# A change to a kernel

A Trainium2 kernel in raw Bass. Each change is traced through the code before it is run; then its result is given, and at the end why.

## The inputs

From the reference program:

~~~python
D_MODEL = 1024
BATCH = 1
SEQ = 512
DEPTH = 1
N_META = 16
D_MIX = D_MODEL
HEAD_DIM = 64
D_ATTN = D_MIX // 2
N_ATTN_HEADS = D_ATTN // HEAD_DIM
D_CONV = D_MIX - D_ATTN
N_CONV_GROUPS = D_CONV // HEAD_DIM
CONV_WIDTH = 3
D_FF = 4 * D_MODEL
Q_BLOCK = 128
EPS = 1e-5
NEG_INF = -1e30
D_IN_PROJ = 3 * D_ATTN + N_ATTN_HEADS + 3 * D_CONV
DEPTH_2 = 2
N_A_LAYERS = DEPTH_2 // 2
N_B_LAYERS = DEPTH_2 - N_A_LAYERS
PLE_DIM = 256
SSM_DIM = D_MODEL
SSM_GROUP_DIM = 16
SSM_GROUPS = SSM_DIM // SSM_GROUP_DIM
SSM_STATE = 64
SSM_CHUNK = 128
N_HEADS = 8
REL_BUCKETS = 32
REL_MAX_EXACT = REL_BUCKETS // 2
REL_MAX_DIST = 128
D_FF_2 = 2816
NEG_INF_2 = -1e30
EPS_2 = 1e-6
_drawn_inputs = setup_inputs
def setup_inputs(seed=0):
    out = dict(first_inputs(seed))
    for name, value in second_inputs(seed + 1).items():
        if name != "x":
            out[name + "_2"] = value
    return out
def setup_inputs(seed=0):
    import zlib
    import numpy as np
    out = dict(_drawn_inputs(seed))
    spreads = {}
    factors = {'out_norm_g': 3.296,
     'norm_mlp_g': 3.592,
     'ssm_norm_2': 5.74,
     'ssm_lambda_re_2': 64.0,
     'k_norm_2': 5.32,
     'attn_norm_2': 4.479,
     'q_norm_2': 3.967,
     'lambda_q1_2': 3.354,
     'lambda_k1_2': 6.48,
     'lambda_k2_2': 7.095,
     'ffn_conv_b_2': 2.773,
     'ple_norm_2': 5.587,
     'subln_2': 3.409}
    for name, (base, spread) in spreads.items():
        noise = np.random.default_rng([zlib.crc32(name.encode()), seed]).standard_normal(out[name].shape)
        drawn = base * np.exp(spread * noise) if base else spread * noise
        out[name] = __import__('jax').numpy.asarray(drawn.astype(out[name].dtype))
    for name, factor in factors.items():
        out[name] = (out[name] * factor).astype(out[name].dtype)
    return out
~~~

## The kernel

This version passes the check below. Parts that the changes do not touch are left out, as marked.

~~~python
from contextlib import ExitStack
import numpy as np
import concourse.bass as bass
from concourse import mybir
F32 = mybir.dt.float32
F32R = mybir.dt.float32r
BF16 = mybir.dt.bfloat16
ACT = mybir.ActivationFunctionType
ALU = mybir.AluOpType
AX_X = mybir.AxisListType.X
P = 128
D = 1024
KT = D // P
SEQ = 512
META = 16
TOK = META + SEQ
HALF = TOK // 2
HD = 64
FFT = 22
FFG = [8, 8, 6]
# ... lines 21 to 29 left out
U_SSM = 96
# ... lines 31 to 39 left out
def column_map():
    at, cols = 0, {}
# ... lines 42 to 48 left out
        cols[name] = at
# ... lines 50 to 52 left out
class Unit:
    def __init__(self, c, i=0, step=4):
        self.c, self.i, self.step = c, i, step
    def n(self, k=0):
        return self.c + k + self.step * self.i
    def ahead(self, k):
        return Unit(self.c + k, self.i, self.step)
    @property
    def slot(self):
        return self.c % 4
    @property
    def round(self):
        return self.c // 2 + self.step // 2 * self.i
class Count:
    def __init__(self, sem):
        self.sem, self.base, self.i, self.rate = sem, 0, 0, 0
    def did(self, ins):
        ins.then_inc(self.sem, 1)
        self.base += 1
        return self.base + self.rate * self.i
# ... lines 73 to 80 left out
def ge(eng, sem, value):
    if not (isinstance(value, int) and value <= 0):
        eng.wait_ge(sem, value)
def one(t, k):
    return t[:, bass.ds(k, 1), :] if not isinstance(k, int) else t[:, k:k + 1, :]
def program(nc, A, out):
    with ExitStack() as ctx:
        build(nc, A, out, ctx)
def build(nc, A, out, ctx):
    def sb(name, shape, dt=F32, c=ctx):
        return c.enter_context(nc.sbuf_tensor(name, shape, dt))
    def sem(name):
        return ctx.enter_context(nc.semaphore(name))
    h = sb("h", [P, KT, TOK])
    with ExitStack() as c:
        a_hi = sb("a_hi", [P, KT, SEQ], F32R, c)
# ... lines 97 to 103 stand in the diff
        vs = sb("vs", [P, 2, TOK], F32, c)
        vp = sb("vp", [P, 2, 4, 2, P], F32, c)
# ... lines 106 to 108 left out
    with ExitStack() as c:
# ... lines 110 to 113 left out
    pw_up = sb("pw_up", [P, 3, 32, 5])
    pw_dn = sb("pw_dn", [P, 2, 32, 4])
# ... lines 116 to 119 left out
    ones = sb("ones", [P, P])
    ones_e = sb("ones_e", [P, P])
# ... lines 122 to 126 left out
    eps5 = sb("eps5", [P, 1])
    eps6 = sb("eps6", [P, 1])
    eps_o = sb("eps_o", [P, 1])
    eps_f = sb("eps_f", [P, 1])
# ... lines 131 to 134 left out
    rt = sb("rt", [P, TOK])
    rstd = sb("rstd", [P, TOK])
    sq = sb("sq", [P, 2, TOK])
    t0 = sb("t0", [P, 2, TOK])
    t1 = sb("t1", [P, 2, TOK])
    t2 = sb("t2", [P, 2, TOK])
    small = sb("small", [P, 4, 8])
    with ExitStack() as c:
# ... lines 143 to 155 stand in the diff
    sb("region_x", [P, 2 * KT * TOK])
    with ExitStack() as c:
# ... lines 158 to 166 left out
    with ExitStack() as c:
        e_r = sb("e_r", [P, 32, P], F32, c)
        e_i = sb("e_i", [P, 32, P], F32, c)
        c_raw = sb("c_raw", [P, 2, 32, 16], F32, c)
        bb = sb("bb", [P, 2, 32, 16], F32, c)
        with ExitStack() as cc:
            b_in_ = sb("b_in_", [P, 2, 32, 16], F32, cc)
            ctmp = sb("ctmp", [P, 4, SEQ], F32, cc)
        with ExitStack() as cc:
            v_b0 = sb("v_b0", [P, 2, 4, 4, 2, 16], F32, cc)
# ... lines 177 to 182 stand in the diff
        q2 = sb("q2", [P, 8, SEQ], F32, c)
        k2 = sb("k2", [P, 8, SEQ], F32, c)
        v2 = sb("v2", [P, 8, SEQ], F32, c)
        spread2 = sb("spread2", [16, KT * P], F32, c)
        with ExitStack() as cc:
            bias0 = sb("bias0", [P, SEQ], F32, cc)
        tab = sb("tab", [8, 640], F32, c)
    with ExitStack() as c:
        with ExitStack() as cc:
            pp = sb("pp", [P, 8, SEQ], F32, cc)
        a2_hi = sb("a2_hi", [P, KT, SEQ], F32R, c)
        a2_lo = sb("a2_lo", [P, KT, SEQ], F32R, c)
# ... lines 195 to 201 stand in the diff
    consts_in = sem("consts_in")
    first_in = sem("first_in")
# ... lines 204 to 206 left out
    lo_ok = sem("lo_ok")
    unit_mm = sem("unit_mm")
    unit_ev = sem("unit_ev")
# ... lines 210 to 213 left out
    stat_mm = sem("stat_mm")
    xhi_ok = sem("xhi_ok")
    xlo_ok = sem("xlo_ok")
    rt_ok = sem("rt_ok")
# ... lines 218 to 255 left out
    ut_a = sem("ut_a")
    ut_p = sem("ut_p")
    par_v = sem("par_v")
    par_a = sem("par_a")
    bc_in = sem("bc_in")
    den_ok = sem("den_ok")
# ... lines 262 to 270 stand in the diff
    tl_ok = sem("tl_ok")
    v_mm = sem("v_mm")
    v_ev = sem("v_ev")
    xs_ok = sem("xs_ok")
    y_mm = sem("y_mm")
    ys_ok = sem("ys_ok")
    ge_ok = sem("ge_ok")
    g_hi = sem("g_hi")
    g_lo = sem("g_lo")
# ... lines 280 to 303 left out
    REAL = slice(META, TOK)
# ... lines 305 to 309 left out
    def fence(e, k):
        e.drain().then_inc(fence_at, 1)
        e.wait_ge(fence_at, 4 * k)
    def load_unit(e, u):
        if not (isinstance(u.i, int) and u.n() < 2):
            e.wait_ge(lo_ok, u.n(-1))
        n = u.n()
        src = A["wstream"][bass.ds(n * P, P), :] if not isinstance(n, int) else A["wstream"][n * P:n * P + P, :]
        e.dma_start(raw[:, u.c % 2, :], src).then_inc(raw_in[u.c % 2], 16)
    def split_hi(e, u):
        e.wait_ge(raw_in[u.c % 2], 16 * (u.round + 1))
        if not (isinstance(u.i, int) and u.n() < 4):
            e.wait_ge(unit_mm, u.n(-3))
        e.activation(w_hi[:, u.slot, :], raw[:, u.c % 2, :], ACT.Copy).then_inc(hi_ok, 1)
    def split_lo(e, u):
        e.wait_ge(hi_ok, u.n(1))
        e.tensor_tensor(w_lo[:, u.slot, :], raw[:, u.c % 2, :], w_hi[:, u.slot, :], ALU.subtract)\
            .then_inc(lo_ok, 1)
    def split_ahead(e, u, split):
        if not (isinstance(u.i, int) and u.n() + 2 >= NU):
            split(e, u.ahead(2))
    def products(e, u, bank, hi, lo, k0=0, kt=KT, w0=0, ready=None):
        for k in range(kt):
            w = slice((w0 + k) * P, (w0 + k + 1) * P)
            if ready:
                ready(e, k)
            for n, (wt, x) in enumerate(((w_hi, hi), (w_hi, lo), (w_lo, hi))):
                last = e.matmul(ps[:, bank, :], wt[:, u.slot, w], x[:, k0 + k, 0:SEQ],
                                start=(k == 0 and n == 0), stop=(k == kt - 1 and n == 2))
        return last
    def unit_pe(e, u, hi, lo, ready=None, kt=KT):
# ... lines 341 to 350 stand in the diff
        return SQUARES[n] + (2 * m + (n == 2) if n in (2, 3) else m) + 1
    def sum_no(n, m):
        return SUMS[n] + (2 * (m - 1) + (n == 2) if n in (2, 3) else m - 1)
    def first_stat_pe(e, m):
        e.wait_ge(sq_ok, m + 1)
        for half in range(2):
            last = e.matmul(ps[:, 4 + half, 0:HALF], ones[:, :], sq[:, m % 2, half * HALF:half * HALF + HALF],
                            start=(m == 0), stop=(m == KT - 1))
        last.then_inc(stat_mm, 1)
    def square_act(e, n, m, scale=1.0):
        src = h[:, m, REAL]
        if m == 0:
            e.wait_ge(stat_mm, 7 + STEP[n] if n != 2 else 7 + STEP[1])
            e.activation(SUM_AT[n], src, ACT.Square, scale=scale).then_inc(sq_ok, 1)
        else:
            k = sum_no(n, m)
            ge(e, sum_ok, k - 1)
            e.activation(sq[:, k % 2, 0:SEQ], src, ACT.Square, scale=scale).then_inc(sq_ok, 1)
    def sum_pool(e, n, m):
# ... lines 370 to 372 left out
            e.wait_ge(sq_ok, square_no(n, 0))
        ge(e, sum_ok, k)
# ... lines 375 to 385 stand in the diff
        e.activation(hi[:, m, 0:cols], src, ACT.Copy, scale=scale).then_inc(xhi_ok, 1)
    def x_dve(e, xn, m, gain, cols=SEQ, hi=x_hi, lo=x_lo):
        src = h[:, m, TOK - cols:TOK]
        scale = vec(gain, m) if gain else gain_fs[:, m:m + 1]
        e.wait_ge(xhi_ok, 8 * xn + m + 1)
        e.scalar_tensor_tensor(lo[:, m, 0:cols], src, scale, hi[:, m, 0:cols], ALU.mult,
                               ALU.subtract).then_inc(xlo_ok, 1)
    def root_act(e, n, eps, cols=SEQ):
        e.wait_ge(stat_mm, 8 + STEP[n])
        ge(e, rstd_ok, STEP[n])
# ... lines 396 to 402 stand in the diff
        to = rstd_f[:, :] if n == 2 else rstd[:, 0:cols]
        e.reciprocal(to, rt[:, 0:cols]).then_inc(rstd_ok, 1)
        e.wait_ge(rstd_ok, STEP[n] + 1)
    roots = t2[0:16, 0, 0:SEQ]
# ... lines 407 to 432 left out
    def head_scale(e, k, y, gain, to=None):
# ... lines 434 to 436 left out
        to = t0[:, k % 2, 0:SEQ] if to is None else to
        e.scalar_tensor_tensor(to, y, gain, ps[:, 6 + k % 2, :], ALU.mult, ALU.mult).then_inc(hn_y, 1)
# ... lines 439 to 447 left out
    def wide_pe(e, u):
# ... lines 449 to 452 left out
        for k in range(KT):
# ... lines 454 to 458 left out
            for n, (wt, x) in enumerate(((w_hi, x_hi), (w_hi, x_lo), (w_lo, x_hi))):
                for half in range(2):
                    last = e.matmul(ps[:, b + half, 0:HALF], wt[:, u.slot, w],
# ... lines 462 to 468 left out
    def f_pe(e):
        e.wait_ge(wflo_ok, 1)
        for k in range(KT):
            for n, (wt, x) in enumerate(((wf_hi, x_hi), (wf_hi, x_lo), (wf_lo, x_hi))):
                for half in range(2):
                    last = e.matmul(ps[0:8, 6 + half, 0:HALF], wt[:, k, :], x[:, k, half * HALF:(half + 1) * HALF],
# ... lines 475 to 517 left out
    def tile_of(t, k, cols=slice(None), rows=slice(None)):
# ... lines 519 to 564 left out
    def scores1_pe(e, g):
# ... lines 566 to 574 left out
        N = (qt + 1) * P
# ... lines 576 to 609 left out
    def attention1_dve(e):
# ... lines 611 to 615 left out
        def normalise(g):
            qt, sl = g % 8 // 2, g % 2
            N = META + (qt + 1) * P
# ... lines 619 to 637 left out
    def attention1_act(e):
        def exps(g):
# ... lines 640 to 643 left out
            N = META + (qt + 1) * P
            e.activation(t0[:, sl, 0:N], scores_flat(sl)[:, SEQ - META:SEQ + (qt + 1) * P], ACT.Exp,
                         bias=small[:, 1, sl:sl + 1], accum_out=small[:, 2, sl:sl + 1]).then_inc(exp_ok, 1)
        def turned(g):
            qt, sl = g % 8 // 2, g % 2
            N = (qt + 1) * P
# ... lines 650 to 662 left out
    def relu2_dve(e, u, s):
        e.wait_ge(unit_mm, u.n(1))
        k = s % 2
        e.tensor_tensor(t0[:, k, 0:SEQ], ps[:, u.slot, :], rstd[:, 0:SEQ], ALU.mult).then_inc(unit_ev, 1)
        ge(e, alo_ok, 8 * u.i + s - 1)
        e.wait_ge(unit_ev, u.n(1))
        e.scalar_tensor_tensor(t1[:, k, 0:SEQ], t0[:, k, 0:SEQ], 0.0, t0[:, k, 0:SEQ], ALU.max, ALU.mult)\
            .then_inc(ay_ok, 1)
    def hidden_hi(e, n, m):
        e.wait_ge(ay_ok, n + 1)
        e.activation(a_hi[:, m, :], t1[:, m % 2, 0:SEQ], ACT.Copy).then_inc(ahi_ok, 1)
# ... lines 674 to 676 left out
    def add_dve(e, u, m, final=False):
        e.wait_ge(unit_mm, u.n(1))
        e.wait_ge(unit_ev, u.n())
        i = e.tensor_tensor(h[:, m, REAL], h[:, m, REAL], ps[:, u.slot, :], ALU.add)
        i.then_inc(unit_ev, 1)
    def units(e, u0, trips, body, first=0, cycle=4, counts=None, rate=0):
        for i in range(first):
            for s in range(cycle):
                body(Unit(u0 + s, i, cycle), s)
        if trips > first:
            with e.Fori(first, trips) as i:
                if counts:
                    counts.loop(i, rate, first)
                for s in range(cycle):
                    body(Unit(u0 + s, i, cycle), s)
# ... lines 692 to 701 stand in the diff
        br, bi = b
        ta, tb, tc, td = tmp
        n.did(e.tensor_tensor(ta, ar, br, ALU.mult))
        n.did(e.tensor_tensor(tb, ai, bi, ALU.mult))
        n.did(e.tensor_tensor(tc, ar, bi, ALU.mult))
        k = n.did(e.tensor_tensor(td, ai, br, ALU.mult))
        e.wait_ge(n.sem, k)
        n.did(e.tensor_tensor(out_r, ta, tb, ALU.subtract if sign > 0 else ALU.add))
        k = n.did(e.tensor_tensor(out_i, tc, td, ALU.add if sign > 0 else ALU.subtract))
        e.wait_ge(n.sem, k)
    S = lambda k: state[:, k, :]
    T4 = lambda w: [t[:, s, 0:w] for t in (t0, t1) for s in range(2)]
    V_DT, V_MAG, V_TH, V_K, V_R, V_SH, V_SIN, V_COS, V_AR, V_AI, V_FR, V_FI, V_M4, V_T, V_W, V_Z = range(16)
# ... lines 715 to 717 left out
    def system_pool(e):
        lr = vecs[:, COL["lam_re"]:COL["lam_re"] + 32]
        li = vecs[:, COL["lam_im"]:COL["lam_im"] + 32]
        def do(ins):
            e.wait_ge(pool_did, pool.did(ins))
# ... lines 723 to 728 left out
        e.tensor_tensor(S(V_T), S(V_T), S(V_W), ALU.add).then_inc(den_ok, 1)
# ... lines 730 to 772 left out
    def tables_pool(e):
        small4 = [S(k) for k in (V_TH, V_K, V_R, V_SH)]
        def do(ins):
            e.wait_ge(pool_did, pool.did(ins))
# ... lines 777 to 801 left out
        e.memset(v_b0[:, :, :, :, :, :], 0.0).then_inc(pads_ok, 1)
        e.memset(c_p0[:, :, :, :, :, :], 0.0).then_inc(pads_ok, 1)
        e.wait_ge(pads_ok, 2)
    def unit_length(e, r, i, s, w):
        def do(ins):
            e.wait_ge(pool_did, pool.did(ins))
        do(e.tensor_tensor(s, r, r, ALU.mult))
        do(e.tensor_tensor(w, i, i, ALU.mult))
        do(e.tensor_tensor(s, s, w, ALU.add))
        do(e.tensor_scalar(s, s, -0.5, 1.5, ALU.mult, ALU.add))
# ... lines 812 to 822 stand in the diff
            im = 2 if n == 5 else 1
            def do(ins):
                e.wait_ge(pool_did, pool.did(ins))
            do(e.tensor_tensor(w[0], x[0], y[0], ALU.mult))
# ... lines 827 to 849 stand in the diff
                last = e.matmul(ps[0:32, 6, q * P:(q + 1) * P], V_B[b][:, k, q, 3, :, :].rearrange("p g c -> p (g c)"),
# ... lines 851 to 871 stand in the diff
        last.then_inc(y_mm, 1)
    def mixer_front_act(e, m):
        e.wait_ge(vb_mm, m + 1)
        ge(e, v_mm, m)
# ... lines 876 to 885 stand in the diff
        for q in range(4):
            for j in range(4):
                dst = sq[32 * q:32 * q + 32, m % 2, 0:SEQ].rearrange("p (c j) -> p j c", j=4)[:, j, :]
# ... lines 889 to 918 stand in the diff
    def glu_act(e, u, m):
        e.wait_ge(unit_mm, u.n(2))
        e.activation(t0[:, m % 2, 0:SEQ], ps[:, (u.slot + 1) % 4, :], ACT.Sigmoid).then_inc(sig_ok, 1)
    def glu_dve(e, u, m):
        e.wait_ge(sig_ok, m + 1)
        e.tensor_tensor(t1[:, m % 2, 0:SEQ], ps[:, u.slot, :], t0[:, m % 2, 0:SEQ], ALU.mult).then_inc(unit_ev, 1)
        e.wait_ge(unit_ev, u.n(1))
        e.tensor_tensor(h[:, m, REAL], h[:, m, REAL], t1[:, m % 2, 0:SEQ], ALU.add).then_inc(unit_ev, 1)
# ... lines 927 to 931 left out
    def up_act(e, layer, g, p0, u, s, norm=None):
# ... lines 933 to 943 left out
        e.wait_ge(unit_ev, u.n(1))
# ... lines 945 to 949 left out
        if s % 2 == 0:
            e.wait_ge(cg_ok, G + 1)
            e.activation(t2[:, k, 0:SEQ], t1[:, 0, 0:SEQ], ACT.Gelu_apprx_tanh).then_inc(gel_ok, 1)
# ... lines 953 to 991 left out
    def ffn(e, who, layer, u0, n):
        gain = f"ple_norm{layer}"
        u = u0
        for kind, g, p0, p1 in FFN_ORDER:
# ... lines 996 to 1019 left out
            else:
                last = g == len(FFG) - 1
                for m in range(KT):
# ... lines 1023 to 1034 left out
                    else:
                        hi, lo = hidden(g)
                        ready = (lambda e, k: e.wait_ge(alo_ok, A0 + pair_n(layer, 8 * g) + k + 1)) if m == 0 else None
# ... lines 1038 to 1048 left out
    def side_projection(e, who, layer, u0):
# ... lines 1050 to 1058 left out
        else:
            e.wait_ge(plo_ok, layer + 1)
            for s in range(2):
# ... lines 1062 to 1064 left out
                for q in range(4):
                    last = products(e, u, q, p_hi, p_lo, kt=2, w0=2 * q)
                last.then_inc(unit_mm, 1)
            e.wait_ge(unit_ev, u0 + 2)
    def side(e, who, layer, u0, n, after=None, lag=0):
# ... lines 1070 to 1107 left out
    def normed(e, who, u0, b, store, gain, hi, lo, ready=None, norm=None, also=None):
# ... lines 1109 to 1157 left out
        to, of = (turned(q_hi, m), tiles4(q2, m)) if b == 2 else (k_hi[:, m, :], k2[:, m, :])
# ... lines 1159 to 1170 left out
        src = bass.AP(scratch.tensor, scratch.offset + p * 640 + 1, [[1, P], [1, SEQ]])
        e.dma_start((bias0, bias1)[p % 2][:, :], src).then_inc(b_in[p % 2], 16)
    ST = (t0, t1, t2)
    def attention2(e, who):
# ... lines 1175 to 1179 left out
        def pe_scores(g):
            p, qt, sl = g // 4, g % 4, g % 2
            N = (qt + 1) * P
            if g >= 2:
                e.wait_ge(nb_ok, 32 + 2 * (g - 1))
            for n, (a, b) in enumerate(((q_hi, k_hi), (q_hi, k_lo), (q_lo, k_hi))):
                for c in range(2):
                    r = slice(HD * c, HD * c + HD)
                    last = e.matmul(ps[:, 2 * sl + c, 0:N], a[r, p, qt * P:(qt + 1) * P], b[r, p, 0:N],
                                    start=(n == 0), stop=(n == 2))
            last.then_inc(s_mm, 1)
        def pe_turn(g):
# ... lines 1192 to 1194 left out
            for j in range(qt + 1):
                last = e.matmul(ps[:, 4 + sl, j * P:(j + 1) * P], ST[g % 3][:, 0, j * P:(j + 1) * P], flip[:, :],
                                start=True, stop=True)
            last.then_inc(pt_mm, 1)
        def pe_pv(g):
# ... lines 1200 to 1203 left out
            for j in range(qt + 1):
                last = e.matmul(ps[:, 6 + p % 2, qt * P:(qt + 1) * P], vtok[:, p % 2, j, :], pt2[:, sl, j, :],
                                start=(j == 0), stop=(j == qt))
            last.then_inc(pv_mm, 1)
        def dve_top(g):
            p, qt, sl = g // 4, g % 4, g % 2
            N = (qt + 1) * P
# ... lines 1211 to 1219 left out
        def dve_mix(g):
            N = (g % 4 + 1) * P
# ... lines 1222 to 1234 left out
        def act_exp(g):
            N = (g % 4 + 1) * P
# ... lines 1237 to 1246 left out
        def act_turn(g):
            qt, sl = g % 4, g % 2
            N = (qt + 1) * P
# ... lines 1250 to 1304 left out
    def _(e):
        e.memset(eps5[:, :], 1e-5).then_inc(consts_ok, 1)
        e.memset(eps6[:, :], 1e-6).then_inc(consts_ok, 1)
        e.memset(eps_o[:, :], 1e-6 / (1.0 - LAM) ** 2).then_inc(consts_ok, 1)
        e.memset(eps_f[:, :], 1e-11).then_inc(consts_ok, 1)
        e.memset(ones_e[:, :], 1e-6).then_inc(consts_ok, 1)
# ... lines 1311 to 1329 left out
        e.wait_ge(unit_ev, 12)
        e.wait_ge(f_ok, 3)
        stage1_pool(e, 0)
        fence(e, 1)
        stage1_pool(e, 1)
        fence(e, 2)
        e.wait_ge(hn_lo, 8)
        e.dma_start(b_in_[:, :, :, :], A["ssm_bc"][:, 0:2, :, :]).then_inc(bc_in, 16)
        e.dma_start(c_raw[:, :, :, :], A["ssm_bc"][:, 2:4, :, :]).then_inc(bc_in, 16)
# ... lines 1339 to 1362 stand in the diff
            for m in range(1, KT):
                sum_pool(e, n, m)
# ... lines 1365 to 1368 left out
        e.wait_ge(tab_out, 16)
        bias_load(e, 0)
# ... lines 1371 to 1380 stand in the diff
            for m in range(1, KT):
                sum_pool(e, n, m)
    @block.scalar
    def _(e):
        e.wait_ge(first_in, 32)
        for m in range(KT):
            e.wait_ge(h_in[m // 2], 16)
            x_act(e, 0, m, "norm_mix", TOK)
            if m in (1, 3):
                split_hi(e, Unit(m // 2))
        e.wait_ge(consts_in, 16 * 7)
        e.wait_ge(consts_ok, 8)
        root_act(e, 0, eps5, TOK)
        e.activation(wf_hi[:, :, :], wf[:, :, :], ACT.Copy).then_inc(wf_ok, 1)
        e.activation(ident_b[:, :], ident[:, :], ACT.Copy).then_inc(wf_ok, 1)
        e.activation(mask_b[:, :], mask[:, :], ACT.Copy).then_inc(wf_ok, 1)
# ... lines 1397 to 1401 left out
        e.activation(S(V_COS), S(V_R), ACT.Sin, scale=0.5).then_inc(par_a, 1)
# ... lines 1403 to 1415 left out
        for m in range(KT):
            u = Unit(U_OUT1 + m)
            split_ahead(e, u, split_hi)
            e.wait_ge(unit_ev, u.n(1))
# ... lines 1420 to 1427 left out
        units(e, U_FF, 3, ff, first=1, cycle=16)
        for s in range(16):
            u = Unit(U_FF + 48 + s)
            split_ahead(e, u, split_hi)
            if s < 8:
                hidden_hi(e, 24 + s, s)
            else:
                m = s - 8
                e.wait_ge(unit_ev, u.n(1))
                if m == 0:
                    e.wait_ge(gain_ok, 1)
# ... lines 1439 to 1464 stand in the diff
            split_ahead(e, u.ahead(1), split_hi)
            glu_act(e, u, m)
            e.wait_ge(unit_ev, u.n(2))
# ... lines 1468 to 1474 left out
        def kv_form(m):
            if m == 0:
                e.wait_ge(unit_mm, U_Q)
            x_act(e, 6, m, "kv_norm")
        side(e, "act", 0, U_GATEA, 5, attn_form, 2)
        normed(e, "act", U_Q, 1, q2, None, None, None, norm=6, also=kv_form)
        e.wait_ge(lam_mm, 1)
# ... lines 1482 to 1490 stand in the diff
            if m == 8:
                head_root(e, 3, P * (1 - LAM) ** 2, eps_o)
        for m in range(8):
            head_hi(e, 24 + m, m)
        for m in range(KT):
            u = Unit(U_WO + m)
            split_ahead(e, u, split_hi)
            e.wait_ge(unit_ev, u.n(1))
# ... lines 1499 to 1503 left out
    def _(e):
# ... lines 1505 to 1526 left out
        units(e, U_CU, 2, conv, counts=dve, rate=10)
# ... lines 1528 to 1555 left out
        units(e, U_FF, 3, ff, first=1, cycle=16)
        e.wait_ge(gain_ok, 2)
        for s in range(16):
            ff(Unit(U_FF + s, 3, 16), s)
            if s > 8:
                x_dve(e, 2, s - 9, None)
        x_dve(e, 2, KT - 1, None)
        def final_form(m):
# ... lines 1564 to 1601 stand in the diff
            split_ahead(e, u.ahead(1), split_lo)
            glu_dve(e, u, m)
# ... lines 1604 to 1606 left out
        n = dve.did(e.memset(t0[:, :, 0:2], 0.0))
# ... lines 1608 to 1619 left out
        e.wait_ge(lam_a, 1)
        n = dve.did(e.tensor_tensor(small[:, 2, 0:1], small[:, 1, 1:2], small[:, 1, 0:1], ALU.subtract))
# ... lines 1622 to 1630 stand in the diff
                head_scale(e, 24 + m, v2[:, m, :], vec("subln"))
            if m:
                head_lo(e, 24 + m - 1, m - 1)
        for m in range(KT):
            u = Unit(U_WO + m)
            split_ahead(e, u, split_lo)
# ... lines 1637 to 1640 left out
        n = dve.did(e.memset(t0[:, :, 0:2], 0.0))
# ... lines 1642 to 1645 left out
    def _(e):
# ... lines 1647 to 1659 left out
        e.wait_ge(unit_ev, U_OUT1)
        for m in range(KT):
            ready = (lambda e, k: e.wait_ge(hn_lo, k + 1)) if m == 0 else None
            unit_pe(e, Unit(U_OUT1 + m), a_hi, a_lo, ready)
        def ff(u, s):
            ready = None
            if s == 0 and isinstance(u.i, int) and u.i == 0:
                ready = lambda e, k: e.wait_ge(xlo_ok, 8 + k + 1)
            if s == 8:
                ready = lambda e, k: e.wait_ge(alo_ok, 8 * u.i + k + 1)
            if s < 8:
                unit_pe(e, u, x_hi, x_lo, ready)
            else:
                unit_pe(e, u, a_hi, a_lo, ready)
            if s == 0 and isinstance(u.i, int) and u.i == 0:
                stat_pe(e, 1)
# ... lines 1676 to 1699 stand in the diff
        ffn(e, "pe", 0, U_FFNA, 5)
        side(e, "pe", 0, U_GATEA, 5)
        normed(e, "pe", U_Q, 1, None, None, a_hi, a_lo, lambda e, k: e.wait_ge(xlo_ok, 40 + k + 1), norm=6)
        e.wait_ge(lam_v, 1)
        e.matmul(ps[:, 7, 0:2], ones[:, :], small[:, 0, 0:2], start=True, stop=True).then_inc(lam_mm, 1)
        e.wait_ge(lam_a, 1)
        e.wait_ge(tab_in, 32)
        e.matmul(ps[0:8, 6, :], rel[:, :], onehot[:, 0:SEQ], start=True, stop=True)
# ... lines 1708 to 1716 stand in the diff
            head_spread(e, 24 + m)
        for m in range(KT):
            ready = (lambda e, k: e.wait_ge(hn_lo, 8 + k + 1)) if m == 0 else None
            unit_pe(e, Unit(U_WO + m), a_hi, a_lo, ready)
        ffn(e, "pe", 1, U_FFNB, 8)
        side(e, "pe", 1, U_GATEB, 8)
def lay_out(x):
    f = np.float32
    def cols(v, parts=P):
# ... lines 1726 to 1768 left out
        for kind, g, p0, p1 in FFN_ORDER:
# ... lines 1770 to 1810 left out
def kernel(**inputs):
# ... lines 1812 to 1815 left out
    A = {n: nc.dram_tensor(f"in_{n}", a.shape, mybir.dt.from_np(a.dtype), kind="ExternalInput").ap()
# ... lines 1817 to 1821 left out
~~~

## The check

Each version is built for the chip and then run in the instruction-level simulator with its race detector on. The run must end, and the outputs must be finite and agree with the reference within bounds. A version can fail by a data race, a semaphore race, a deadlock, NaN or inf, wrong values, a read of memory that it has not written, or a refusal by the build. The simulator fills memory that was never written with NaN and refuses most reads of bytes that still belong to an earlier tile.

## Change 1, to the kernel above

~~~diff
--- before.py
+++ after.py
@@ -97,7 +97,6 @@
         a_lo = sb("a_lo", [P, KT, SEQ], F32R, c)
     with ExitStack() as c:
         u_t = sb("u_t", [P, 32, P], F32, c)
-        rstd_f = sb("rstd_f", [P, SEQ], F32, c)
     with ExitStack() as c:
         qs = sb("qs", [P, 2, 2, SEQ], F32, c)
         ks = sb("ks", [P, 2, TOK], F32, c)
@@ -143,13 +142,6 @@
         x_hi = sb("x_hi", [P, KT, TOK], F32R, c)
         x_lo = sb("x_lo", [P, KT, TOK], F32R, c)
     with ExitStack() as c:
-        v_b1 = sb("v_b1", [P, 2, 4, 4, 2, 16], F32, c)
-        c_p1 = sb("c_p1", [P, 2, 4, 5, 2, 16], F32, c)
-        c_p2 = sb("c_p2", [P, 2, 4, 5, 2, 16], F32, c)
-        v_l = sb("v_l", [P, 2, 4, P], F32, c)
-        t_l = sb("t_l", [P, 4, P], F32, c)
-        x_s = sb("x_s", [P, 2, 4, P + 1], F32, c)
-    with ExitStack() as c:
         vtok = sb("vtok", [P, 2, 4, P], F32, c)
         pt2 = sb("pt2", [P, 2, 4, P], F32, c)
         bias1 = sb("bias1", [P, SEQ], F32, c)
@@ -177,6 +169,15 @@
             c_p0 = sb("c_p0", [P, 2, 4, 5, 2, 16], F32, cc)
             mtmp = sb("mtmp", [P, 4, 320], F32, cc)
     with ExitStack() as c:
+        ev = sb("ev", [P, 2, 2048], F32, c)
+        cp = sb("cp", [P, 3, 1280], F32, c)
+        v_l = sb("v_l", [P, 2, 4, P], F32, c)
+        t_l = sb("t_l", [P, 2, 4, P], F32, c)
+        x_s = sb("x_s", [P, 2, 4, P + 1], F32, c)
+        m4 = sb("m4", [P, 2, 4, P], F32, c)
+        st_u = sb("st_u", [P, 2, SEQ], F32, c)
+        rstd_f = sb("rstd_f", [P, SEQ], F32, c)
+    with ExitStack() as c:
         k_hi = sb("k_hi", [P, 8, SEQ], F32R, c)
         k_lo = sb("k_lo", [P, 8, SEQ], F32R, c)
     with ExitStack() as c:
@@ -195,7 +196,10 @@
         p_raw = sb("p_raw", [P, 2, SEQ], F32, c)
         p_hi = sb("p_hi", [P, 2, SEQ], F32R, c)
         p_lo = sb("p_lo", [P, 2, SEQ], F32R, c)
-    V_B, C_P = (v_b0, v_b1), (c_p0, c_p1, c_p2)
+    V_B = [ev[:, b, 1024:2048].rearrange("p (k q j g c) -> p k q j g c", k=2, q=4, j=4, g=2) for b in range(2)]
+    C_P = [cp[:, b, :].rearrange("p (k q j g c) -> p k q j g c", k=2, q=4, j=5, g=2) for b in range(3)]
+    mix_ev = nc.dram_tensor("mix_ev", (8, P, 2048), F32, kind="Internal").ap()
+    mix_cp = nc.dram_tensor("mix_cp", (8, P, 1280), F32, kind="Internal").ap()
     onehot = t1.rearrange("p a b -> p (a b)")[0:33, 0:640]
     scratch = nc.dram_tensor("scratch", (8, 640), F32, kind="Internal").ap()
     ps = ctx.enter_context(nc.psum_tensor("ps", [P, 8, SEQ], F32))
@@ -262,9 +266,12 @@
     inv_ok = sem("inv_ok")
     dt_ok = sem("dt_ok")
     pads_ok = sem("pads_ok")
-    tables_ok = sem("tables_ok")
-    vb_ok = sem("vb_ok")
-    cp_ok = sem("cp_ok")
+    e_out = sem("e_out")
+    vb_out = sem("vb_out")
+    cp_out = sem("cp_out")
+    ev_in = [sem(f"ev_in{k}") for k in range(2)]
+    cp_in = [sem(f"cp_in{k}") for k in range(3)]
+    m4_ok = sem("m4_ok")
     vb_mm = sem("vb_mm")
     g_mm = sem("g_mm")
     vl_ok = sem("vl_ok")
@@ -341,10 +348,16 @@
         e.wait_ge(lo_ok, u.n(1))
         e.wait_ge(unit_ev, u.n(-3))
         products(e, u, u.slot, hi, lo, kt=kt, ready=ready).then_inc(unit_mm, 1)
+    def ssm_unit_pe(e, m, ready):
+        u = Unit(U_SSM + m)
+        e.wait_ge(lo_ok, u.n(1))
+        e.wait_ge(unit_ev, u.n(-3) if m < 2 else u.n(-1))
+        products(e, u, m % 2, x_hi, x_lo, ready=ready).then_inc(unit_mm, 1)
     XN = {0: 0, 1: 1, 3: 2, 4: 3, 5: 4, 6: 5, 7: 7, 8: 8}
     STEP = {0: 0, 1: 1, 3: 2, 2: 3, 4: 4, 5: 5, 6: 6, 7: 7, 8: 8}
     SQUARES = {1: 8, 2: 16, 3: 16, 4: 32, 5: 40, 6: 48, 7: 56, 8: 64}
     SUMS = {1: 0, 2: 7, 3: 7, 4: 21, 5: 28, 6: 35, 7: 42, 8: 49}
+    STAT = {2: 3, 3: 7}
     SUM_AT = {1: t2[:, 1, 0:SEQ], 2: t2[:, 0, 0:SEQ], 3: t2[:, 1, 0:SEQ], 4: t2[:, 1, 0:SEQ], 5: t2[:, 1, 0:SEQ],
               6: p_raw[:, 0, :], 7: t2[:, 1, 0:SEQ], 8: t2[:, 1, 0:SEQ]}
     def square_no(n, m):
@@ -375,11 +388,12 @@
         e.tensor_tensor(SUM_AT[n], SUM_AT[n], sq[:, k % 2, 0:SEQ], ALU.add).then_inc(sum_ok, 1)
     def stat_pe(e, n):
         e.wait_ge(sum_ok, sum_no(n, 7) + 1)
-        ge(e, rt_ok, STEP[n])
+        if n != 2:
+            ge(e, rt_ok, STEP[n])
         if n == 3:
             e.wait_ge(sum_ok, sum_no(2, 7) + 1)
-            e.matmul(ps[:, 4, :], ones_e[:, :], SUM_AT[2], start=True, stop=False)
-        e.matmul(ps[:, 4, :], ones[:, :], SUM_AT[n], start=(n != 3), stop=True).then_inc(stat_mm, 1)
+            e.matmul(ps[:, STAT[n], :], ones_e[:, :], SUM_AT[2], start=True, stop=False)
+        e.matmul(ps[:, STAT.get(n, 4), :], ones[:, :], SUM_AT[n], start=(n != 3), stop=True).then_inc(stat_mm, 1)
     def x_act(e, n, m, gain, cols=SEQ, hi=x_hi):
         src = h[:, m, TOK - cols:TOK]
         scale = vec(gain, m) if gain else gain_fs[:, m:m + 1]
@@ -396,7 +410,7 @@
         if cols > SEQ:
             o, i = halves(rt[:, :]), ps[:, 4:6, 0:HALF]
         else:
-            o, i = rt[:, 0:cols], ps[:, 4, 0:cols]
+            o, i = rt[:, 0:cols], ps[:, STAT.get(n, 4), 0:cols]
         e.activation(o, i, ACT.Sqrt, bias=eps[:, 0:1], scale=1.0 / D).then_inc(rt_ok, 1)
     def root_dve(e, n, cols=SEQ):
         e.wait_ge(rt_ok, STEP[n] + 1)
@@ -692,10 +706,10 @@
             if counts:
                 counts.leave(trips, first)
     def spread_u(e, u, m, q, j, who):
-        src = t0[32 * q:32 * q + 32, m % 2 if isinstance(m, int) else u.slot % 2, 0:SEQ]
+        src = st_u[32 * q:32 * q + 32, m % 2, :]
         src = src.rearrange("p (c j) -> p j c", j=4)[:, j:j + 1, :]
         k = 4 * m + q
-        dst = u_t[32 * j:32 * j + 32, bass.ds(k, 1), :] if not isinstance(k, int) else u_t[32 * j:32 * j + 32, k:k + 1, :]
+        dst = u_t[32 * j:32 * j + 32, k:k + 1, :]
         return (e.activation(dst, src, ACT.Copy) if who == "a" else e.tensor_copy(dst, src))
     def cmul(e, n, out_r, out_i, a, b, tmp, sign=1):
         ar, ai = a
@@ -812,11 +826,9 @@
         do(e.tensor_tensor(r, r, s, ALU.mult))
         do(e.tensor_tensor(i, i, s, ALU.mult))
     def matrices_pool(e, m):
-        b = m % 2
         pr_ = slice(4 * m, 4 * m + 4)
-        ge(e, g_mm, m - 1)
-        ge(e, y_mm, m - 2)
-        for dst, src, pw, n, done in ((V_B[b], bb, pw_dn, 4, vb_ok), (C_P[m % 3], c_raw, pw_up, 5, cp_ok)):
+        for dst, src, pw, n, to, out_ok in ((v_b0, bb, pw_dn, 4, mix_ev[m, :, 1024:2048], vb_out),
+                                            (c_p0, c_raw, pw_up, 5, mix_cp[m, :, :], cp_out)):
             w = [mtmp[:, k, 0:64 * n].rearrange("p (q j c) -> p q j c", q=4, j=n) for k in range(4)]
             x = [src[:, k, pr_, :].unsqueeze(2).to_broadcast([P, 4, n, 16]) for k in range(2)]
             y = [pw[:, k, pr_, :].unsqueeze(3).to_broadcast([P, 4, n, 16]) for k in range(3 if n == 5 else 2)]
@@ -827,23 +839,38 @@
             do(e.tensor_tensor(w[1], x[1], y[1], ALU.mult))
             do(e.tensor_tensor(w[2], x[0], y[im], ALU.mult))
             do(e.tensor_tensor(w[3], x[1], y[0], ALU.mult))
+            ge(e, out_ok, 16 * m)
             for g in range(2):
                 r = slice(HD * g, HD * g + HD)
                 do(e.tensor_tensor(dst[r, 0, :, :, g, :], w[0][r], w[1][r], ALU.subtract))
                 do(e.tensor_tensor(dst[r, 1, :, :, g, :], w[2][r], w[3][r],
                                    ALU.subtract if n == 5 else ALU.add))
-            e.drain().then_inc(done, 1)
-    VB = ((0, 1), (3, 7))
-    def mixer_front_pe(e, m):
+            e.dma_start(to, dst.rearrange("p k q j g c -> p (k q j g c)")).then_inc(out_ok, 16)
+    def tables_out(e):
+        for k, t in enumerate((e_r, e_i)):
+            e.dma_start(mix_ev[:, :, SEQ * k:SEQ * k + SEQ].rearrange("m p f -> p m f"),
+                        t[:, :, :].rearrange("p (m q) c -> p m (q c)", m=8)).then_inc(e_out, 16)
+    def tables_stored(e):
+        e.wait_ge(e_out, 16 * 2)
+        e.wait_ge(vb_out, 16 * 8)
+        e.wait_ge(cp_out, 16 * 8)
+    def ev_load(e, m):
+        e.dma_start(ev[:, m % 2, :], mix_ev[m, :, :]).then_inc(ev_in[m % 2], 16)
+    def cp_load(e, m):
+        e.dma_start(cp[:, m % 3, :], mix_cp[m, :, :]).then_inc(cp_in[m % 3], 16)
+    def decay_pool(e, m):
+        e.tensor_copy(m4[:, m % 2, :, 1:P], S(V_M4)[:, 4 * m:4 * m + 4].unsqueeze(2).to_broadcast([P, 4, P - 1]))\
+            .then_inc(m4_ok, 1)
+    def mixer_tables_pe(e, m):
         b = m % 2
-        e.wait_ge(vb_ok, m + 1)
+        e.wait_ge(ev_in[b], 16 * (m // 2 + 1))
         ge(e, vl_ok, 2 * m)
         for k in range(2):
             for q in range(4):
                 last = e.transpose(ps[:, 4 + k, q * P:(q + 1) * P],
                                    V_B[b][:, k, q, :, :, :].rearrange("p j g c -> p (j g c)"), ident[:, :])
         last.then_inc(vb_mm, 1)
-        e.wait_ge(cp_ok, m + 1)
+        e.wait_ge(cp_in[m % 3], 16 * (m // 3 + 1))
         ge(e, tl_ok, 4 * m)
         for q in range(4):
             for k in range(2):
@@ -851,21 +878,25 @@
                                 C_P[m % 3][:, k, q, 0:4, :, :].rearrange("p j g c -> p (j g c)"),
                                 start=(k == 0), stop=(k == 1))
         last.then_inc(g_mm, 1)
+    def mixer_states_pe(e, m):
         e.wait_ge(vl_ok, 2 * m + 2)
-        ge(e, v_ev, m - 1)
+        e.wait_ge(ut_a, 8 * m + 8)
+        e.wait_ge(ut_p, 8 * m + 8)
+        if m == 0:
+            e.wait_ge(rt_ok, STEP[2] + 1)
+        ge(e, v_ev, m)
         for k in range(2):
             for q in range(4):
-                last = e.matmul(ps[:, VB[m % 2][k], q * P:(q + 1) * P], v_l[:, k, q, :], u_t[:, 4 * m + q, :],
+                last = e.matmul(ps[:, 2 + k, q * P:(q + 1) * P], v_l[:, k, q, :], u_t[:, 4 * m + q, :],
                                 start=True, stop=True)
         last.then_inc(v_mm, 1)
     def mixer_back_pe(e, m):
-        b = m % 2
         e.wait_ge(tl_ok, 4 * m + 4)
         e.wait_ge(xs_ok, m + 1)
         ge(e, ys_ok, 4 * m)
         for q in range(4):
-            o = ps[:, 2, q * P:(q + 1) * P]
-            e.matmul(o, t_l[:, q, :], u_t[:, 4 * m + q, :], start=True, stop=False)
+            o = ps[:, 7, q * P:(q + 1) * P]
+            e.matmul(o, t_l[:, m % 2, q, :], u_t[:, 4 * m + q, :], start=True, stop=False)
             for k in range(2):
                 last = e.matmul(o, C_P[m % 3][:, k, q, 1:5, :, :].rearrange("p j g c -> p (j g c)"),
                                 x_s[:, k, q, 0:P], start=False, stop=(k == 1))
@@ -876,10 +907,12 @@
         for k in range(2):
             e.activation(v_l[:, k, :, :].rearrange("p q c -> p (q c)"), ps[:, 4 + k, :], ACT.Copy).then_inc(vl_ok, 1)
         e.wait_ge(g_mm, m + 1)
-        ge(e, y_mm, m)
+        if m == 0:
+            e.wait_ge(pads_ok, 4)
+        ge(e, y_mm, m - 1)
         g = ps[0:32, 6, :].rearrange("p (q c) -> p q c", q=4)
         for j in range(4):
-            e.activation(t_l[32 * j:32 * j + 32, :, 32 * j:P], g[:, :, 0:P - 32 * j], ACT.Copy).then_inc(tl_ok, 1)
+            e.activation(t_l[32 * j:32 * j + 32, m % 2, :, 32 * j:P], g[:, :, 0:P - 32 * j], ACT.Copy).then_inc(tl_ok, 1)
     def mixer_back_act(e, m):
         e.wait_ge(ys_ok, 4 * m + 4)
         ge(e, g_lo, m - 1)
@@ -889,30 +922,30 @@
                 e.activation(dst, u_t[32 * j:32 * j + 32, 4 * m + q, :], ACT.Gelu_apprx_tanh).then_inc(ge_ok, 1)
         e.wait_ge(ge_ok, 16 * m + 16)
         e.activation(a_hi[:, m, :], sq[:, m % 2, 0:SEQ], ACT.Copy).then_inc(g_hi, 1)
-    def mixer_dve(e, m):
+    def rotation(m):
+        return [ev[:, m % 2, SEQ * k:SEQ * k + SEQ] for k in range(2)]
+    def mixer_scan_dve(e, m):
         e.wait_ge(v_mm, m + 1)
-        er, ei = (t[:, 4 * m:4 * m + 4, :].rearrange("p q c -> p (q c)") for t in (e_r, e_i))
         z = [t2[:, k, 0:SEQ] for k in range(2)]
-        w = T4(SEQ)
-        cmul(e, dve, z[0], z[1], (er, ei), (ps[:, VB[m % 2][0], :], ps[:, VB[m % 2][1], :]), w, -1)
+        cmul(e, dve, z[0], z[1], rotation(m), (ps[:, 2, :], ps[:, 3, :]), T4(SEQ), -1)
         e.drain().then_inc(v_ev, 1)
+        e.wait_ge(m4_ok, m + 1)
         for k in range(2):
-            for q in range(4):
-                c = slice(q * P, (q + 1) * P)
-                n = dve.did(e.tensor_tensor_scan(t0[:, k, c], S(V_M4)[:, 4 * m + q:4 * m + q + 1].to_broadcast([P, P]),
-                                                 t2[:, k, c], 0.0, ALU.mult, ALU.add))
+            n = dve.did(e.tensor_tensor_scan(t0[:, k, 0:SEQ], m4[:, m % 2, :, :].rearrange("p q c -> p (q c)"),
+                                             t2[:, k, 0:SEQ], 0.0, ALU.mult, ALU.add))
         e.wait_ge(dve_did, n)
+    def mixer_states_dve(e, m):
         ge(e, y_mm, m)
         q4 = lambda t: t.rearrange("p (q c) -> p q c", q=4)
         x = [x_s[:, k, :, 1:P + 1] for k in range(2)]
-        cmul(e, dve, x[0], x[1], (q4(er), q4(ei)), (q4(t0[:, 0, 0:SEQ]), q4(t0[:, 1, 0:SEQ])),
+        cmul(e, dve, x[0], x[1], [q4(t) for t in rotation(m)], (q4(t0[:, 0, 0:SEQ]), q4(t0[:, 1, 0:SEQ])),
              [q4(t) for t in (t1[:, 0, 0:SEQ], t1[:, 1, 0:SEQ], t2[:, 0, 0:SEQ], t2[:, 1, 0:SEQ])])
         e.drain().then_inc(xs_ok, 1)
     def mixer_out_dve(e, m):
         e.wait_ge(y_mm, m + 1)
         for q in range(4):
             e.scalar_tensor_tensor(u_t[:, 4 * m + q, :], u_t[:, 4 * m + q, :], vec("ssm_d", 4 * m + q),
-                                   ps[:, 2, q * P:(q + 1) * P], ALU.mult, ALU.add).then_inc(ys_ok, 1)
+                                   ps[:, 7, q * P:(q + 1) * P], ALU.mult, ALU.add).then_inc(ys_ok, 1)
     def mixer_lo_dve(e, m):
         e.wait_ge(g_hi, m + 1)
         e.tensor_tensor(a_lo[:, m, :], sq[:, m % 2, 0:SEQ], a_hi[:, m, :], ALU.subtract).then_inc(g_lo, 1)
@@ -1339,24 +1372,33 @@
         for m in range(1, KT):
             sum_pool(e, 1, m)
         tables_pool(e)
-        e.drain().then_inc(tables_ok, 1)
-        matrices_pool(e, 0)
+        tables_out(e)
+        for m in range(8):
+            matrices_pool(e, m)
+        tables_stored(e)
+        for m in range(2):
+            ev_load(e, m)
+            cp_load(e, m)
         for m in range(1, KT):
             sum_pool(e, 3, m)
             sum_pool(e, 2, m)
-        def spread(u, s):
-            e.wait_ge(unit_ev, u.n(1))
-            m = u.n(-U_SSM)
+        e.memset(m4[:, :, :, 0:1], 0.0).then_inc(pads_ok, 1)
+        e.wait_ge(pads_ok, 3)
+        for m in range(KT):
+            decay_pool(e, m)
+            e.wait_ge(unit_ev, U_SSM + m + 1)
             for q in range(4):
                 for j in (2, 3):
-                    ge(e, ut_p, 8 * m + 2 * q + j - 2)
-                    spread_u(e, u, m, q, j, "p").then_inc(ut_p, 1)
-        units(e, U_SSM, 2, spread, 2)
-        fence(e, 3)
-        e.wait_ge(pads_ok, 7)
-        for m in range(1, 8):
-            matrices_pool(e, m)
-        fence(e, 4)
+                    spread_u(e, None, m, q, j, "p").then_inc(ut_p, 1)
+            if m == 0:
+                cp_load(e, 2)
+            if m and m < KT - 1:
+                e.wait_ge(xs_ok, m)
+                ev_load(e, m + 1)
+                if m >= 2:
+                    e.wait_ge(y_mm, m - 1)
+                    cp_load(e, m + 1)
+        e.wait_ge(g_lo, 8)
         e.dma_start(spread2[:, :], A["spread"]).then_inc(tab_in, 16)
         e.dma_start(p_raw[:, :, :], A["pT"][:, 0, :, :]).then_inc(p_in, 16)
         for n in (4, 5, 6):
@@ -1371,10 +1413,10 @@
         for b in (2, 3):
             for m in range(KT):
                 qk_pool(e, b, m)
-        fence(e, 5)
+        fence(e, 3)
         for p in range(1, 8):
             bias_load(e, p)
-        fence(e, 6)
+        fence(e, 4)
         e.wait_ge(hn_lo, 16)
         e.dma_start(p_raw[:, :, :], A["pT"][:, 1, :, :]).then_inc(p_in, 16)
         for n in (7, 8):
@@ -1439,26 +1481,20 @@
                 x_act(e, 3, m, None)
                 square_act(e, 3, m, vec("final_norm", m))
                 square_act(e, 2, m)
-        def spread(u, s):
-            split_ahead(e, u, split_hi)
-            m = u.n(-U_SSM)
-            if m == 0:
-                root_act(e, 3, eps_f)
-            if m == 1:
-                root_act(e, 2, eps5)
-            e.wait_ge(unit_ev, u.n(1))
-            for q in range(4):
-                for j in (0, 1):
-                    spread_u(e, u, m, q, j, "a").then_inc(ut_a, 1)
-        units(e, U_SSM, 2, spread, 2)
-        fence(e, 3)
-        e.wait_ge(pads_ok, 7)
-        for m in range(8 + 2):
-            if m < 8:
-                mixer_front_act(e, m)
-            if m >= 2:
-                mixer_back_act(e, m - 2)
-        fence(e, 4)
+        for i in range(KT + 2):
+            if i < KT:
+                u = Unit(U_SSM + i)
+                split_ahead(e, u, split_hi)
+                if i == 0:
+                    root_act(e, 3, eps_f)
+                    root_act(e, 2, eps5)
+                e.wait_ge(unit_ev, u.n(1))
+                for q in range(4):
+                    for j in (0, 1):
+                        spread_u(e, u, i, q, j, "a").then_inc(ut_a, 1)
+                mixer_front_act(e, i)
+            if i >= 2:
+                mixer_back_act(e, i - 2)
         for m in range(KT):
             u = Unit(U_GLU + 2 * m)
             split_ahead(e, u, split_hi)
@@ -1482,9 +1518,9 @@
         e.activation(small[:, 1, 0:2], ps[:, 7, 0:2], ACT.Exp).then_inc(lam_a, 1)
         normed(e, "act", U_KV, 2, k2, None, None, None)
         normed(e, "act", U_KV + 8, 3, v2, None, None, None)
-        fence(e, 5)
+        fence(e, 3)
         attention2(e, "act")
-        fence(e, 6)
+        fence(e, 4)
         for m in range(8 + 1):
             if m < 8:
                 head_sq(e, 24 + m, v2[:, m, :])
@@ -1564,38 +1600,33 @@
             e.wait_ge(sq_ok, square_no(2, m))
             e.scalar_tensor_tensor(h[:, m, REAL], h[:, m, REAL], vec("final_norm", m), rstd_f[:, :],
                                    ALU.mult, ALU.mult).then_inc(h_fin, 1)
-        def project_u(u, s):
-            split_ahead(e, u, split_lo)
-            m = u.n(-U_SSM)
-            if m == 0:
+        tables_stored(e)
+        e.memset(t_l[:, :, :, :], 0.0).then_inc(pads_ok, 1)
+        e.memset(x_s[:, :, :, 0:1], 0.0).then_inc(pads_ok, 1)
+        for i in range(KT + 2):
+            if i < KT:
+                split_ahead(e, Unit(U_SSM + i), split_lo)
+            if i == 0:
                 root_dve(e, 3)
-            e.wait_ge(unit_mm, u.n(1))
-            ge(e, ut_a, 8 * (m - 1))
-            ge(e, ut_p, 8 * (m - 1))
-            e.tensor_tensor(t0[:, s % 2, 0:SEQ], ps[:, u.slot, :], rstd[:, 0:SEQ], ALU.mult).then_inc(unit_ev, 1)
-            if m == 1:
+                e.wait_ge(pads_ok, 4)
+            if 1 <= i <= KT:
+                mixer_scan_dve(e, i - 1)
+            if i < KT:
+                u = Unit(U_SSM + i)
+                e.wait_ge(unit_mm, u.n(1))
+                ge(e, ut_a, 8 * (i - 1))
+                ge(e, ut_p, 8 * (i - 1))
+                e.tensor_tensor(st_u[:, i % 2, :], ps[:, i % 2, :], rstd[:, 0:SEQ], ALU.mult).then_inc(unit_ev, 1)
+            if i == 0:
                 root_dve(e, 2)
-            if m:
-                final_form(m - 1)
-        units(e, U_SSM, 2, project_u, 2)
-        final_form(KT - 1)
-        fence(e, 3)
-        for t in (v_b1, c_p1, c_p2):
-            e.memset(t[:], 0.0).then_inc(pads_ok, 1)
-        e.memset(t_l[:, :, :], 0.0).then_inc(pads_ok, 1)
-        e.memset(x_s[:, :, :, 0:1], 0.0).then_inc(pads_ok, 1)
-        e.wait_ge(pads_ok, 7)
-        e.wait_ge(tables_ok, 1)
-        for m in range(8 + 1):
-            if m < 8:
-                mixer_dve(e, m)
-            if m >= 3:
-                mixer_lo_dve(e, m - 3)
-            if m:
-                mixer_out_dve(e, m - 1)
-        mixer_lo_dve(e, 6)
+            if 1 <= i <= KT:
+                mixer_states_dve(e, i - 1)
+                final_form(i - 1)
+            if i >= 2:
+                mixer_out_dve(e, i - 2)
+            if i >= 3:
+                mixer_lo_dve(e, i - 3)
         mixer_lo_dve(e, 7)
-        fence(e, 4)
         for m in range(KT):
             u = Unit(U_GLU + 2 * m)
             split_ahead(e, u, split_lo)
@@ -1622,9 +1653,9 @@
         e.wait_ge(dve_did, n)
         dve.did(e.memset(lam_pair[:, 0:1], 1.0))
         n = dve.did(e.tensor_scalar(lam_pair[:, 1:2], small[:, 2, 0:1], -LAM, None, ALU.add))
-        fence(e, 5)
+        fence(e, 3)
         attention2(e, "dve")
-        fence(e, 6)
+        fence(e, 4)
         head_inverse(e, 3)
         for m in range(8 + 1):
             if m < 8:
@@ -1676,24 +1707,18 @@
         units(e, U_FF, 3, ff, first=1, cycle=16)
         for s in range(16):
             ff(Unit(U_FF + s, 3, 16), s)
-        def project_u(u, s):
-            ready = None
-            if isinstance(u.i, int) and s == 0:
-                ready = lambda e, k: e.wait_ge(xlo_ok, 16 + k + 1)
-            unit_pe(e, u, x_hi, x_lo, ready)
-            m = u.n(-U_SSM)
-            if m == 0:
-                stat_pe(e, 3)
-            if m == 1:
-                stat_pe(e, 2)
-        units(e, U_SSM, 2, project_u, 2)
-        fence(e, 3)
-        for m in range(8 + 1):
-            if m < 8:
-                mixer_front_pe(e, m)
-            if m:
-                mixer_back_pe(e, m - 1)
-        fence(e, 4)
+        for i in range(KT + 2):
+            if 1 <= i <= KT:
+                mixer_states_pe(e, i - 1)
+            if i < KT:
+                ssm_unit_pe(e, i, (lambda e, k: e.wait_ge(xlo_ok, 16 + k + 1)) if i == 0 else None)
+                if i == 0:
+                    stat_pe(e, 3)
+                    stat_pe(e, 2)
+            if i >= 2:
+                mixer_back_pe(e, i - 2)
+            if i < KT:
+                mixer_tables_pe(e, i)
         for m in range(2 * KT):
             ready = (lambda e, k: e.wait_ge(g_lo, k + 1)) if m == 0 else None
             unit_pe(e, Unit(U_GLU + m), a_hi, a_lo, ready)
@@ -1708,9 +1733,9 @@
         e.matmul(ps[0:8, 7, 0:P], rel[:, :], onehot[:, SEQ:640], start=True, stop=True).then_inc(tab_mm, 1)
         normed(e, "pe", U_KV, 2, None, None, x_hi, x_lo, lambda e, k: e.wait_ge(xlo_ok, 48 + k + 1))
         normed(e, "pe", U_KV + 8, 3, None, None, x_hi, x_lo)
-        fence(e, 5)
+        fence(e, 3)
         attention2(e, "pe")
-        fence(e, 6)
+        fence(e, 4)
         for m in range(8):
             head_pe(e, 24 + m, 1)
         for m in range(8):
~~~

### Trace

1. Hunks in order.
 - `rstd_f` leaves its place behind `u_t`. `v_b1`, `c_p1`, `c_p2`, `v_l`, `t_l`, `x_s` leave the x_hi/x_lo region.
 - A new overlay on the e_r region holds `ev`, `cp`, `v_l`, `t_l` (two slots), `x_s`, `m4`, `st_u`, `rstd_f`.
 - `V_B` and `C_P` become views of `ev` and `cp`; DRAM buffers `mix_ev` and `mix_cp` appear.
 - New semaphores are `e_out`, `vb_out`, `cp_out`, `ev_in`, `cp_in`, `m4_ok`. `tables_ok`, `vb_ok`, `cp_ok` go.
 - `ssm_unit_pe` uses banks 0/1. The statistics of n=2 and n=3 move to banks 3 and 7. The V products take banks 2/3 and y takes bank 7.
 - `spread_u` reads `st_u`. `matrices_pool` stores through DMA. The mixer functions are split and the scan becomes one instruction per k.
 - The Pool, ACT, DVE and PE streams merge projection and mixer. Two fences go and the later ones are renumbered. `pads_ok` waits become 3 on Pool and 4 on DVE and ACT.

2. Overlay, in floats per partition. The old contents are e_r 0–4096, e_i to 8192, c_raw to 9216, bb to 10240, v_b0 to 11264, c_p0 to 12544, mtmp to 13824. The new contents are ev 0–4096, cp to 7936, v_l to 8960, t_l to 9984, x_s to 11016, m4 to 12040, st_u to 13064, rstd_f to 13576. The peak does not grow. Can a new tile be written while an old one is still read? Pool and DVE both call `tables_stored`, which waits for the full totals 32, 128 and 128. ACT writes v_l after `vb_mm`, which follows `ev_in`, issued after that call. Those totals close it.

3. DMA stores in `matrices_pool`. The next m overwrites v_b0 only after `ge(e, out_ok, 16 * m)`, so one store per semaphore is in flight. The inputs of each store were awaited by `do`. The two e_out stores are awaited together at 32. The tail of the e_r/e_i computation is left out, so nothing is concluded about it.

4. Reloads. `ev_load(m+1)` waits `xs_ok` m. At m=1 the load of ev 2 follows `mixer_states_dve(0)`, the last reader of slot 0's rotation; PE's transposes of 0 precede it through vl_ok and v_mm. At m=6 ev 7 follows xs_ok 6. `cp_load(m+1)` at m=2 waits y_mm 1 and overwrites slot 0, used by back(0). The PE wait `16 * (m // 3 + 1)` is 48 for m=7, slot 1, after loads 1, 4 and 7. Correct.

5. PSUM. Unit m=2 writes bank 0 and waits `u.n(-1)` = 97, which means unit 96 was evacuated. Units 96 and 97 wait 93 and 94, covering old slots 0 and 1. Stat 2 in bank 3 needs unit 95 out: ACT squares m=7 only after unit_ev 96, and the sum waits for that square. `mixer_states_pe(0)` waits rt_ok 4, so both roots have been read. Banks 4/5 wait vl_ok 2m, bank 6 tl_ok 4m, bank 7 ys_ok 4m. GLU units begin after back(7), which waited xs_ok 8, behind every DVE read of banks 0–3. No collision is visible.

6. Slots in SBUF. DVE writes st_u at i=2 after ut_a 8 and ut_p 8, so block 0 was spread. t_l slot 0 at m=2 waits y_mm 1. m4 slot 0 at m=2 follows the previous Pool trip's xs_ok 1, which is after scan 0; at m=7, xs_ok 6 covers scan 5. a_hi overlays u_t: block m is overwritten after ge_ok 16m+16, when gelu has read it. a_lo no longer meets rstd_f, since that tile moved. `spread2` and `p_raw` load after g_lo 8, whose chain passes the last y_mm and the last spreads.

7. Scan value: column 0 of each 128 in m4 is zero, so the state restarts at each q, and the other columns carry V_M4. This equals four scans with initial 0.0.

8. Deadlock. At i=0 DVE does root 3, ACT root 3 then root 2 (rstd_ok 3 comes from DVE), and PE the unit, both statistics and tables 0. At i=1 PE states 0 needs front_act 0 and the spreads, both from i=0. At i=2 PE back(0) needs xs_ok 1 from DVE i=1, ACT front(2) needs y_mm 1, and ACT back(0) needs ys_ok 4 from DVE i=2, which needs v_mm 2 and unit_mm 99, both raised by PE before any wait of its own on ACT's i=2 work. At i=9 only back, out and lo remain. No cycle.

9. `pads_ok`. `tables_pool` raises it to 2 and waits 2, before any other increment, because DVE comes after `tables_stored`. Three further increments follow. Pool: `e.memset(m4[:, :, :, 0:1], 0.0).then_inc(pads_ok, 1)`. DVE: memset of t_l, then of x_s column 0. The total is 5, whereas the waits are 3 and 4. Are they ordered? Pool reaches its memset after `sum_pool(e, 2, 7)`, which waits on sq_ok. DVE reaches its own after `x_dve(e, 2, KT - 1, None)` and `tables_stored`. Neither side waits for the other between there and its increment.

10. The Pool's `e.wait_ge(pads_ok, 3)` is meant for its m4 memset. Starting from 2, DVE's t_l memset alone makes 3, so either increment meets it. DVE's `e.wait_ge(pads_ok, 4)` is meant for its own two. ACT waits for 4 as well. The removed code waited for 7, the full total, in every place; the new waits stop short of 5.

11. Does data suffer? ACT's t_l write is safe: any route to 4 includes at least one DVE increment, t_l's being first in the FIFO. m4's column 0 and x_s's column are written by the engines whose later signals release the readers. The Trainium skill's GPSIMD reference says consecutive Pool instructions are no barrier between cores, though each core here keeps its own partitions. Wrong values are therefore unlikely; the ambiguous wait remains.

12. Weighing: banks, slots, reloads and the order of work hold. The fault is `pads_ok`, shared by unordered Pool and DVE increments with an intermediate wait of 3 on Pool. This stands in the code on every schedule, and a race detector that follows semaphores should report it at that wait, before any data race on m4 or x_s. The forecast is a semaphore race, with a pass the alternative if the detector accepts the ambiguity.

Verdict before the run: it fails with a semaphore race (chance of passing: 20 in 100).

### Result

The version failed with a semaphore race.

~~~text
SemaphoreRace: Pool (I-1023) waits for semaphore $163 pads_ok >= 3, which can be met by DVE (I-5572) (incremented it to 3) and also by Pool (I-1021) (incremented it to 5): on hardware the wait may pass after either.
~~~

## Trying a fix

Steps 9 and 10 found it: I-1021 is likely Pool's m4 memset and I-5572 DVE's t_l memset, either able to satisfy pads_ok >= 3. Pool's increment needs its own count; m4_ok, raised only by Pool, serves, leaving DVE's and ACT's waits for 4 exact.

~~~diff
--- before.py
+++ after.py
@@ -930,5 +930,5 @@
         cmul(e, dve, z[0], z[1], rotation(m), (ps[:, 2, :], ps[:, 3, :]), T4(SEQ), -1)
         e.drain().then_inc(v_ev, 1)
-        e.wait_ge(m4_ok, m + 1)
+        e.wait_ge(m4_ok, m + 2)
         for k in range(2):
             n = dve.did(e.tensor_tensor_scan(t0[:, k, 0:SEQ], m4[:, m % 2, :, :].rearrange("p q c -> p (q c)"),
@@ -1383,6 +1383,6 @@
             sum_pool(e, 3, m)
             sum_pool(e, 2, m)
-        e.memset(m4[:, :, :, 0:1], 0.0).then_inc(pads_ok, 1)
-        e.wait_ge(pads_ok, 3)
+        e.memset(m4[:, :, :, 0:1], 0.0).then_inc(m4_ok, 1)
+        e.wait_ge(m4_ok, 1)
         for m in range(KT):
             decay_pool(e, m)
~~~

pads_ok now ends at 4: two Pool increments, awaited before the stores, then two from DVE behind tables_stored, so 4 is the full total. m4_ok is 1 after the memset and m + 2 after decay_pool(m), matching the scan's new wait. No semaphore or space is added. The remaining risk is a second fault in the merged streams, hidden because the check stopped here; the printed banks, slots and waits show none. Chance of passing: 76 in 100.

The patched version failed with a data race.

~~~text
RaceCondition: Serialization hazard (Pool instruction with Q7 core 4 writing SBUF partitions 64-79 then Pool instruction with Q7 core 0 writing SBUF partitions 64-79): the earlier instruction is Pool instruction #476 and engine Pool is only synchronized with Pool instructions through #475 when the current instruction issues; two Q7 cores both reading, or both writing, the same 16 SBUF partitions at the same time can corrupt data and hang the Pool engine (seen on trn2 hardware). Make the Pool engine wait for the earlier instruction's completion before it issues the current one.
Earlier instruction:
I-1023 :  PL TensorCopy wait:S[m4_ok]>=1 out=[dt.float32@m4_set+1:[[1024, 128], [128, 4], [1, 127]]] in=[dt.float32@state_set+384:[[512, 128], [1, 4], [0, 127]]]  update:S[m4_ok]++1
Current instruction:
[cut]
~~~

### A second try, on top of the first

The pads_ok fault is gone; another it hid now shows. Pool #476, I-1023, is decay_pool(0)'s TensorCopy into m4 over all partitions, so core 4 serves 64-79. The current instruction is cut; likely it is the first spread_u with j = 2, whose destination u_t starts at partition 64, served by core 0. The wait on unit_ev between them orders DVE only, not the copy. The change put decay_pool in the loop without awaiting it. The reverse slip stands at the next trip: decay_pool(m + 1) follows spreads of block m that nothing awaited, as xs_ok m proves only block m - 1. Pool must wait m4_ok >= m + 2 before the spreads and ut_p >= 8 * m before the copy. The eight spreads use cores 0 and 1 on matching halves and write disjoint parts of `u_t`, so need no waits between them.

~~~diff
--- before.py
+++ after.py
@@ -1386,5 +1386,7 @@
         e.wait_ge(m4_ok, 1)
         for m in range(KT):
+            ge(e, ut_p, 8 * m)
             decay_pool(e, m)
+            e.wait_ge(m4_ok, m + 2)
             e.wait_ge(unit_ev, U_SSM + m + 1)
             for q in range(4):
~~~

After memset and copies 0 to m, m4_ok is m + 2; after m blocks of eight spreads, ut_p is 8 * m. Both counts are raised by earlier Pool work alone, so the waits end and separate copy from spreads both ways. After the loop, g_lo 8 proves every spread and copy finished. The risk is a further fault in the merged streams that this stop hid, or a stricter reading of the eight adjacent spreads. Chance of passing: 77 in 100.

The patched version passed the check.

The runs confirm both cures in the simulator (the patched version was not run on a chip). The wait on `m4_ok` closes the reported hazard. The one on `ut_p` closes the reverse one by the code, untested alone. Given up is the overlap of each copy with the spreads around it. The first try's "the printed banks, slots and waits show none" was false: nothing printed separated `decay_pool` from `spread_u`.

## Why change 1 failed

Two rules decide the case. From the first message: a wait that different unordered increments can meet is refused. The removed code waited for 7, the full total of `pads_ok`, in every place, and so was safe.

From the second message: two Q7 cores must not both read, or both write, the same 16 partitions at once, so the Pool engine has to wait for the earlier instruction's completion. Cores are counted from the operand's start partition, hence a Pool instruction over all partitions and one that starts at 64 divide the partitions differently. Before the change no `decay_pool` stood among the spreads, and each spread but the first waited on `ut_p` for those before it.

On a chip an early pass looks harmless. `decay_pool` writes columns 1 to 127, not column 0, and DVE scans only after a later Pool instruction's `m4_ok`. The Trainium skill's TensorE page calls GPSIMD strict FIFO per Q7, so that signal comes after the memset on every core.

The trace in hindsight. Steps 9 and 10 decided the first fault: they hold, and the verdict named it. The second fault slipped past step 11, whose clause "each core here keeps its own partitions" is false: core 4 writes partitions 64-79 in the full-width copy, while core 0 writes them in an instruction that starts at 64. Step 12's claim that the order of work holds falls with it for the Pool stream. The overlay sums of step 2 (13824 old, 13576 new), the 48 of step 4, the 97 of step 5 and the 99 of step 8 recount correctly. As for the waits of 4 named in step 10, in the patched version 4 is the total. Its pass also supports the steps on banks, reloads and deadlock in the simulator, not on the chip. Step 3 left one tail open as unseen.

To carry over. When initialisations move to another engine while sharing a semaphore, recount every increment and ask whether each wait equals the full total. A lower value is safe where every increment that it does not count is ordered after the wait, or after the increments that it counts; otherwise, if different unordered increments can meet the wait, it is a semaphore race even when the data would survive. When Pool instructions with different start partitions follow each other with no wait between them, work out which core serves each 16 partitions and put a wait between them where two different cores would both read, or both write, the same 16, in both directions of a loop.
